# A change to a kernel

A Trainium2 kernel in raw Bass. Each change is traced through the code before it is run; then its result is given, and at the end why.

## The inputs

From the reference program:

~~~python
D_MODEL = 1024
BATCH = 1
SEQ = 512
DEPTH = 2
N_MIXERS = 2
HEAD_DIM = 128
N_MAIN_HEADS = 12
N_MEM_HEADS = 4
N_MEM = 256
INNER = (N_MAIN_HEADS + N_MEM_HEADS) * HEAD_DIM
MAIN_W = N_MAIN_HEADS * HEAD_DIM
MEM_W = N_MEM_HEADS * HEAD_DIM
RET_KEY_DIM = HEAD_DIM // 2
BLOCK_Q = 128
RET_CHUNK = 128
ROPE_BASE = 10000.0
EPS = 1e-6
NEG = -1e30
FOX_IN = 3 * MAIN_W + N_MAIN_HEADS + MEM_W + INNER
RET_IN = 2 * N_MAIN_HEADS * RET_KEY_DIM + MAIN_W + MEM_W + INNER
N_FOX = len(range(0, DEPTH, N_MIXERS))
N_RET = len(range(1, DEPTH, N_MIXERS))
DEPTH_2 = 1
CHUNK = 64
CONV_A_GROUPS = 8
CONV_A_GROUP_DIM = D_MODEL // 16
CONV_A_DIM = CONV_A_GROUPS * CONV_A_GROUP_DIM
CONV_A_WIDTH = 3
DN_HEADS = 4
DN_HEAD_DIM = D_MODEL // 8
DN_DIM = DN_HEADS * DN_HEAD_DIM
DN_CONV_WIDTH = 4
MIX_DIM = CONV_A_DIM + DN_DIM
IN_PROJ_DIM = 3 * CONV_A_DIM + 4 * DN_DIM + 2 * DN_HEADS
N_GROUPS = 4
EXPERTS_PER_GROUP = 8
N_EXPERTS = N_GROUPS * EXPERTS_PER_GROUP
TOP_K = 2
def setup_inputs(seed=0):
    out = dict(first_inputs(seed))
    for name, value in second_inputs(seed + 1).items():
        if name != "x":
            out[name + "_2"] = value
    return out
def setup_inputs(seed=0):
    import zlib
    import numpy as np
    out = dict(_drawn_inputs(seed))
    spreads = {}
    factors = {'mem_norm_g': 6.966}
    for name, (base, spread) in spreads.items():
        noise = np.random.default_rng([zlib.crc32(name.encode()), seed]).standard_normal(out[name].shape)
        drawn = base * np.exp(spread * noise) if base else spread * noise
        out[name] = __import__('jax').numpy.asarray(drawn.astype(out[name].dtype))
    for name, factor in factors.items():
        out[name] = (out[name] * factor).astype(out[name].dtype)
    return out
~~~

## The kernel

This version passes the check below. Parts that the changes do not touch are left out, as marked.

~~~python
import concourse.bass as bass
from concourse import mybir
from contextlib import ExitStack
F32 = mybir.dt.float32
F32R = mybir.dt.float32r
I32 = mybir.dt.int32
ALU = mybir.AluOpType
ACT = mybir.ActivationFunctionType
AX = mybir.AxisListType
P = 128
S = 512
D = 1024
# ... lines 13 to 23 left out
C_ID, C_ONE, C_TRI, C_STRI, C_CM, C_CMT, C_PERM, C_BD, C_LVL = [P * n for n in range(9)]
NLVL = 7
C_END = C_LVL + NLVL * P
# ... lines 27 to 33 left out
CAP = 64
# ... lines 35 to 117 left out
        for half in range(2):
            panel(kind, 2, layer=2, half=half)
    for half in range(2):
        for kind in ("ah", "ac", "ab"):
            panel(kind, 2, layer=2, half=half)
    for half in range(2):
# ... lines 124 to 127 left out
def panel_weights(pn, g):
    L, kind = pn["layer"], pn["kind"]
    if kind == "o":
        r0 = MAIN_W + 256 * pn["g"] if pn["g"] < 2 else 256 * (pn["g"] - 2)
        return g["w_out"][L][r0:r0 + 256].reshape(2, P, D)
    if kind == "o2":
        return g["w_out_2"][0][256 * pn["g"]:256 * pn["g"] + 256].reshape(2, P, D)
    width = 256
    if kind in ("kmT", "vm"):
        w, cols = g["w_mem_kv"][pn["src"]], [256 * pn["half"] + (MEM_W if kind == "vm" else 0)]
    elif L == 2:
        w = g["w_in_2"][0]
        cols = [S * ("ah", "ab", "ac", "cq", "ck", "cv", "gz").index(kind) + 256 * pn["half"]]
# ... lines 141 to 156 left out
def packed_panel(np, pn, g):
    rows = panel_weights(pn, g)
    return np.concatenate([np.concatenate(r, axis=1) if isinstance(r, list) else r for r in rows], axis=1)
def program(nc, A, out):
# ... lines 161 to 211 left out
    with ExitStack() as ctx:
# ... lines 213 to 223 left out
        cst, o_c = at("cst", [P, C_END])
# ... lines 225 to 285 left out
        def half(a, l, odd):
            return a.rearrange("p (q two w) -> p q two w", two=2, w=1 << l)[:, :, odd, :]
        def half4(a, odd):
            return a.rearrange("p (h n two) -> p h n two", n=64, two=2)[:, :, :, odd]
        lo_a, _ = at("lo_a", [P, 4, 256], offset=o_gbc)
        lo_b, _ = at("lo_b", [P, 4, 256], offset=o_f)
        def lt_odd(l):
            return (lo_a, lo_b)[l % 2]
        def cols_key(l, c):
            return 8 * l - 14 + c
        def cols_turn(l, c):
# ... lines 297 to 302 stand in the diff
        T_, _ = at("T", [P, 4, S], offset=o_hT)
        TT, _ = at("TT", [P, 4, S], offset=o_hT + 8192)
        U, _ = at("U", [P, 4, S], offset=o_hT + 16384)
        LT, _ = at("LT", [P, 4, S], offset=o_hT + 24576)
        nw, iT, ob = T_, LT, gk
        SS, _ = at("SS", [P, 2, S], offset=o_hT + 16384)
        vnw, _ = at("vnw", [P, 2, S], offset=o_hT + 16384 + 4096)
        yb_hi, _ = at("yb_hi", [P, 4, S], F32R, offset=o_hT)
        yb_lo, _ = at("yb_lo", [P, 4, S], F32R, offset=o_hT + 8192)
        vecs = st_[:, 140:140 + V_END]
        rowc = st_[:, 205:205 + R_END]
# ... lines 314 to 406 left out
        PJ = [ctx.enter_context(nc.psum_tensor(f"PJ{i}", [P, D], F32)) for i in range(2)]
        PB = [ctx.enter_context(nc.psum_tensor(f"PB{i}", [P, S], F32)) for i in range(4)]
        PS, PT, PO = PB[0:2], PB[2], PB[3]
        def sem(name):
            return ctx.enter_context(nc.semaphore(name))
# ... lines 412 to 463 left out
        g_tr, g_vn, g_kg, g_D, g_dT, g_kk, g_LT, g_col, g_umm, g_uc, g_tmm, g_tup = [
            sem(n) for n in ("g_tr", "g_vn", "g_kg", "g_D", "g_dT", "g_kk", "g_LT", "g_col", "g_umm", "g_uc", "g_tmm",
                             "g_tup")]
# ... lines 467 to 469 left out
        g_tt, g_T, g_kr = sem("g_tt"), sem("g_T"), sem("g_kr")
# ... lines 471 to 498 left out
        ident = cst[:, C_ID:C_ID + P]
# ... lines 500 to 518 left out
        def _(sp):
            sp.dma_start(xn[:], A["mem"].rearrange("(t p) d -> p t d", p=P)).then_inc(s_mem, 16)
            sp.dma_start(cst[:, C_ID:C_ID + P], A["cst"][:, C_ID:C_ID + P]).then_inc(s_id, 16)
            kv_back = [n for n, pn in enumerate(panels) if pn["layer"] == 1][0]
            for n, pn in enumerate(panels):
# ... lines 524 to 534 left out
                if n == 4:
                    sp.dma_start(cst[:, C_ONE:], A["cst"][:, C_ONE:]).then_inc(s_cst, 16)
                    sp.dma_start(wn_raw[:], A["wn"].rearrange("(k p) n -> p k n", p=P)).then_inc(s_const, 16)
                    sp.dma_start(fb, A["rows"].broadcast_to([P, 20])).then_inc(s_const, 16)
                    sp.dma_start(vecs, A["vecs"]).then_inc(s_const, 16)
                    sp.dma_start(rowc, A["rowc"].broadcast_to([P, R_END])).then_inc(s_const, 16)
# ... lines 541 to 587 left out
        def _(pool):
            pool.dma_start(gbc[:], A["gains"][2:3, :].broadcast_to([P, D])).then_inc(s_gain, 16)
            for L in range(2):
# ... lines 591 to 594 left out
                pool.dma_start(gbx[:], A["gains"][L:L + 1, :].broadcast_to([P, D])).then_inc(s_gx, 16)
# ... lines 596 to 611 left out
            pool.dma_start(gbc[:], A["gains"][6:7, :].broadcast_to([P, D])).then_inc(s_gain, 16)
            pool.wait_ge(s_read, NUNIT)
            pool.dma_start(gbx[:], A["gains"][3:4, :].broadcast_to([P, D])).then_inc(s_gx, 16)
# ... lines 615 to 619 left out
            pool.wait_ge(g_umm, 4 * (NLVL - 1))
            pool.dma_start(gbc[:], A["gains"][4:5, :].broadcast_to([P, D])).then_inc(s_gain, 16)
# ... lines 622 to 653 left out
            pool.dma_start(g_end[:], A["gains"][5:6, :].broadcast_to([P, D])).then_inc(s_gain, 16)
# ... lines 655 to 667 left out
        def _(act):
# ... lines 669 to 676 left out
            def split_hi(n, j):
# ... lines 678 to 683 left out
                act.activation(w_hi[:, n % SPLIT, j * w:(j + 1) * w], w_raw[:, n % RAW, j * w:(j + 1) * w],
                               ACT.Copy).then_inc(hi_done, 1)
# ... lines 686 to 704 left out
            def norm_hi(n):
                kind, nt = NORMS[n]
                dst = mT_hi if kind == "mem" else hT_hi
                for q in range(2 * nt):
                    t, hf = q // 2, q % 2
                    act.wait_ge(n_tr, 2 * tiles_before[n] + q + 1)
                    act.activation(dst[:, 4 * hf:4 * hf + 4, t * P:(t + 1) * P],
                                   PB[q % 4][:].rearrange("p (a b) -> p a b", a=4), ACT.Copy).then_inc(n_hi, 1)
            def narrow_out(n, w):
                act.wait_ge(nr_mm, n + 1)
                act.activation(nT[0:w, :], PB[1][0:w, :], ACT.Copy).then_inc(nr_sb, 1)
# ... lines 716 to 720 left out
            def forget_out():
                act.wait_ge(f_cum, 1)
                act.activation(negc[:], PB[1][0:NMAIN, :], ACT.Copy, scale=-1.0).then_inc(f_sc, 1)
            def slot(k, layer):
# ... lines 725 to 729 left out
                if in_layer(k - 1, layer) and units[k - 1]["kind"] != "ret":
# ... lines 731 to 734 left out
                    act.activation(pT[:, (k - 1) % 2, 0:un["w"]], PT[:, 0:un["w"]], ACT.Copy).then_inc(t_copied, 1)
# ... lines 736 to 747 left out
            def evacuate(s):
                st = steps[s]
                L, kind, c, pj = st["layer"], st["kind"], st["c"], PJ[s % 2]
# ... lines 751 to 753 left out
                if kind in ("cq", "ck", "cv"):
# ... lines 755 to 759 left out
                    act.activation(sg[:, m % 2, 3:3 + S], pj[:, 0:S], ACT.Copy).then_inc(freed_act, 1)
                    return
                if kind == "ah":
                    if st["half"]:
                        act.wait_ge(q_fin, 9 + c)
                    act.activation(hb[:, c, :], pj[:, 0:S], ACT.Copy).then_inc(freed_act, 1)
                    return
                if kind == "gz":
                    act.wait_ge(freed_dve, z_freed[tz_before[s] - 1])
                    act.wait_ge(si_done, 12)
                    act.activation(tz2[:], pj[:, 0:S], ACT.Tanh, scale=0.5).then_inc(tz_ready, 1)
                    return
                if kind == "kmT":
                    m = 2 * st["half"] + c
                    dst = kvS[:, m * NM:(m + 1) * NM] if st["src"] else kmT[:, m, :]
                    act.activation(dst, pj[:, 0:NM], ACT.Copy).then_inc(freed_act, 1)
                    return
                if kind == "vm":
                    hs = slice(256 * st["half"], 256 * st["half"] + 256)
                    m = NMEM * NM + c * MEM_W
                    dst = kvS[:, m + hs.start:m + hs.stop] if st["src"] else vm[:, c, hs]
                    act.activation(dst, pj[:, 0:256], ACT.Copy).then_inc(freed_act, 1)
# ... lines 782 to 785 left out
                if kind == "z":
                    if tz_before[s]:
                        act.wait_ge(freed_dve, z_freed[tz_before[s] - 1])
                    act.activation(tz[:], pj[:, 0:S], ACT.Tanh, scale=0.5).then_inc(tz_ready, 1)
# ... lines 790 to 793 left out
                if kind == "q":
                    act.activation(qT[:, g % 2, c, :], pj[:, 0:S], ACT.Copy).then_inc(freed_act, 1)
                elif kind == "k":
                    act.activation(kT[:, g % 2, c, :], pj[:, 0:S], ACT.Copy).then_inc(freed_act, 1)
                elif kind == "v":
                    act.activation(v[:, g % 2, 2 * c:2 * c + 2, :].rearrange("p a b -> p (a b)"), pj[:, 0:S],
                                   ACT.Copy).then_inc(freed_act, 1)
                elif kind == "rqk":
                    act.activation((qT, kT)[c][:, g % 2, 1, :], pj[:, 0:S], ACT.Copy,
# ... lines 803 to 822 left out
            def roots(s):
                rs_ = root_group(s)
                for r in rs_:
                    act.wait_ge(q_sum, r + 9)
                    link(act.activation(sq2[:, r % 4, :], PJ[norm_steps[r] % 2][:, S:2 * S], ACT.Ln,
# ... lines 828 to 841 left out
            def decay_out():
# ... lines 843 to 845 left out
                act.activation(gT[:], PB[1][0:4, :], ACT.Copy).then_inc(d_sc, 1)
# ... lines 847 to 856 left out
            def delta_net():
                act.wait_ge(g_kk, 1)
                act.activation(half4(TT[:].rearrange("p c n -> p (c n)"), 0),
                               half4(ident, 0).broadcast_to([P, 16, 64]), ACT.Copy).then_inc(g_col, 1)
                for c in range(4):
                    act.wait_ge(g_tr, c + 1)
                    act.activation(vn[:, c, :], PJ[c // 2][:, (c % 2) * S:(c % 2 + 1) * S], ACT.Copy,
                                   scale=0.5).then_inc(g_vn, 1)
                def first_T(c):
                    act.wait_ge(g_tt, c + 1)
                    act.activation(T_[:, c, :], PB[c][:], ACT.Copy).then_inc(g_T, 1)
                def key_rows(c):
                    act.wait_ge(g_tr, 5 + c)
                    act.activation(kg[:, c, :], PJ[c // 2][:, (c % 2) * S:(c % 2 + 1) * S],
                                   ACT.Copy).then_inc(g_kr, 1)
# ... lines 872 to 879 left out
                for l in range(1, NLVL):
                    if l == 2:
                        act.activation(gbr, gbr, ACT.Exp).then_inc(g_eg, 1)
                    if l < NLVL - 1:
                        act.wait_ge(g_LT, 4)
                        for c in range(4):
                            if l >= 3:
                                act.wait_ge(g_umm, 4 * (l - 2) + c + 1)
                            act.activation(lt_odd(l + 1)[:, c, :].rearrange("p (q w) -> p q w", w=2 << l),
                                           half(LT[:, c, :], l + 1, 1), ACT.Copy).then_inc(g_col, 1)
                        for c in range(4):
# ... lines 891 to 901 stand in the diff
                key_sums(0)
                key_sums(1)
                for c in range(4):
                    if c in (1, 2):
                        key_sums(c + 1)
                    act.wait_ge(g_omm, c + 1)
                    act.activation(ob[:, :, c * P:(c + 1) * P], PJ[1][:, S:2 * S].rearrange("p (h n) -> p h n", h=4),
                                   ACT.Copy).then_inc(g_oe, 1)
                act.wait_ge(g_oe, 4)
                for h in range(4):
                    act.activation(ky[:, h, :], ob[:, h, :], ACT.Square).then_inc(y_sq, 1)
# ... lines 913 to 918 left out
            def y_high(h):
                act.wait_ge(y_t, h + 1)
                act.activation(yb_hi[:, h, :], gz[:, h, :], ACT.Copy).then_inc(y_sd, 1)
# ... lines 922 to 951 left out
            def tile_hi(n, t):
                dst = rT_hi if n == 6 else hT_hi
                for hf in range(2):
                    act.wait_ge(n_tr, 2 * (tiles_before[n] + t) + hf + 1)
                    act.activation(dst[:, 4 * hf:4 * hf + 4, t * P:(t + 1) * P],
                                   tile_bank(n, t, hf)[:].rearrange("p (a b) -> p a b", a=4),
                                   ACT.Copy).then_inc(n_hi, 1)
# ... lines 959 to 965 left out
            for s, st in enumerate(steps):
# ... lines 967 to 1009 left out
                if s == narrow_step - 3:
                    act.wait_ge(s_const, 64)
                    act.activation(wn_hi[:], wn_raw[:], ACT.Copy).then_inc(s_wn, 1)
# ... lines 1013 to 1027 left out
            def router_logits_out(t):
                ts = slice(t * P, (t + 1) * P)
                act.wait_ge(nr_mm, 3 + t)
                act.activation(nT[0:36, ts], (PB[1], PJ[0])[t % 2][0:36, ts], ACT.Copy).then_inc(nr_sb, 1)
# ... lines 1032 to 1034 left out
            act.dma_start(toks[:], A["toks"].broadcast_to([P, S])).then_inc(s_tok, 16)
# ... lines 1036 to 1039 left out
            def x_copy_act(buf, bank=PB[0][:]):
                return act.activation(xT[:, buf, 0:4, :].rearrange("p a b -> p (a b)"), bank, ACT.Copy)
            def tanh_half(i):
                return act.activation(th[:, i, :], PJ[0][:, S * i:S * i + 256], ACT.Tanh, scale=0.5)
            def mT_copy(i):
                return act.activation(mT[:, i, :], PJ[1][:, S * i:S * i + 256], ACT.Copy)
            def y_copy(i):
                return act.activation(yh[:, i, :], PJ[1][:, S * i:S * i + S], ACT.Copy)
# ... lines 1048 to 1056 left out
            for e in range(NE + 1):
# ... lines 1058 to 1072 left out
                if e == 0:
                    act.wait_ge(r_x1, 1)
                    act.activation(xs[:, 1, 0:S], PB[2][:], ACT.Copy).then_inc(r_xc, 1)
# ... lines 1076 to 1101 left out
            act.activation(x[:, 0, :], xs[:, 1, :], ACT.Copy, scale=rstd[:, 0:1]).then_inc(f_out, 1)
        @block.vector
        def _(dve):
# ... lines 1105 to 1163 left out
            def forget_in():
                dve.wait_ge(f_mm, 1)
                dve.tensor_tensor(logf.rearrange("p (t h) -> p t h", t=NT),
                                  PB[0][:, 0:48].rearrange("p (t h) -> p t h", t=NT),
                                  fb[:, 0:NMAIN].unsqueeze(1).broadcast_to([P, NT, NMAIN]),
                                  ALU.add).then_inc(f_dve, 1)
# ... lines 1170 to 1246 left out
            def rotate(s):
# ... lines 1248 to 1254 left out
                dve.tensor_tensor(rt[:], PJ[s % 2][:, S:2 * S], rope[:, 1, :], ALU.mult).then_inc(freed_dve, 1)
# ... lines 1256 to 1258 left out
                dve.tensor_tensor(buf[:, 0, :], rt[:], buf[:, 1, :], ALU.add).then_inc(rot_done, 1)
            def evacuate(s):
                st = steps[s]
                kind, c, pj = st["kind"], st["c"], PJ[s % 2]
                if kind == "z":
# ... lines 1264 to 1266 left out
                    dve.scalar_tensor_tensor(zs[:, st["g"] % 2, c, :], tz[:], 1.0, pj[:, 0:S],
                                             ALU.add, ALU.mult).then_inc(freed_dve, 1)
                elif kind == "gz":
                    dve.wait_ge(tz_ready, tz_before[s] + 1)
                    y = gz[:, 2 * st["half"] + c, :]
                    dve.scalar_tensor_tensor(y, tz2[:], 1.0, pj[:, 0:S], ALU.add, ALU.mult).then_inc(freed_dve, 1)
# ... lines 1273 to 1278 left out
                elif kind == "ac":
# ... lines 1280 to 1282 left out
                    dve.tensor_tensor(sg[:, c, 3:3 + S], pj[:, 0:S], hb[:, c, :], ALU.mult).then_inc(freed_dve, 1)
                    dve.wait_ge(freed_dve, st["freed"][1])
                    conv(hb[:, c, :], sg[:, c, 1:], V_ACONV + 3 * m, 3, a_h)
                elif kind == "ab":
                    dve.wait_ge(mm_done, s + 1)
                    dve.wait_ge(a_h, norm_steps.index(s) - 7)
                    dve.tensor_tensor(hb[:, c, :], pj[:, 0:S], hb[:, c, :], ALU.mult).then_inc(freed_dve, 1)
                elif kind in ("o", "o2"):
# ... lines 1291 to 1293 left out
                    dve.tensor_tensor(x[:, c, :], x[:, c, :], pj[:], ALU.add).then_inc(freed_dve, 1)
            def conv(dst, src, w0, width, done):
                link(dve.tensor_scalar(dst, src[:, 0:S], vecs[:, w0:w0 + 1], None, ALU.mult))
                for j in range(1, width):
                    ins = dve.scalar_tensor_tensor(dst, src[:, j:j + S], vecs[:, w0 + j:w0 + j + 1], dst,
                                                   ALU.mult, ALU.add)
# ... lines 1300 to 1302 left out
            def silu(s):
                if s in conv_steps:
# ... lines 1305 to 1307 left out
                    dve.scalar_tensor_tensor(y, tz2[:], 1.0, y, ALU.add, ALU.mult).then_inc(si_done, 1)
# ... lines 1309 to 1330 left out
            def decay_in():
# ... lines 1332 to 1334 left out
                dve.tensor_tensor(ba[:, :, 4:8], raw[:, :, 4:8],
                                  fb[:, NMAIN + 4:NMAIN + 8].unsqueeze(1).broadcast_to([P, 4, 4]),
                                  ALU.add).then_inc(d_dve, 1)
            def decay_logs():
                dve.wait_ge(d_sc, 1)
                link(dve.tensor_scalar(bexp, bexp, 1.0, None, ALU.add))
                link(dve.reciprocal(beta, bexp))
                link(dve.tensor_scalar(nbeta, beta, -1.0, None, ALU.mult))
                link(dve.scalar_tensor_tensor(c4(lg), ba[:, :, 4:8], 0.0, c4(aabs), ALU.max, ALU.add))
                link(dve.tensor_tensor(c4(lg), c4(lg), nea.unsqueeze(1).broadcast_to([P, 4, 4]), ALU.mult))
# ... lines 1345 to 1357 left out
            def per_head(col, c):
                return col[:, 4 * c:4 * c + 4].unsqueeze(2).broadcast_to([P, 4, P])
            def decay_mask(c):
                dve.tensor_tensor(heads(DT[:, c, :]), gbr[:, :, c * P:(c + 1) * P],
                                  cst[:, C_CMT:C_CMT + P].unsqueeze(1).broadcast_to([P, 4, P]),
                                  ALU.add).then_inc(g_D, 1)
# ... lines 1364 to 1366 left out
            def pj_(c):
                return PJ[c // 2][:, (c % 2) * S:(c % 2 + 1) * S]
            def delta_net():
                one = half4(ident, 1).broadcast_to([P, 4, 64])
                first = half4(cst[:, C_LVL:C_LVL + P], 1).broadcast_to([P, 4, 64])
                for c in range(4):
                    dve.wait_ge(g_kk, c + 1)
                    dve.tensor_tensor(LT[:, c, :], PB[c][:], dTb[:, c, :], ALU.mult).then_inc(g_LT, 1)
                    dve.wait_ge(g_LT, c + 1)
                    link(dve.tensor_tensor(half4(TT[:, c, :], 1), half4(LT[:, c, :], 1), first, ALU.mult))
                    dve.tensor_tensor(half4(TT[:, c, :], 1), half4(TT[:, c, :], 1), one, ALU.add).then_inc(g_tup, 1)
                for j in held:
                    split_lo(steps[gdn_step - 1]["panel"] + 2, j)
# ... lines 1380 to 1397 stand in the diff
                        link(dve.tensor_tensor(heads(kd[:, c, :]), heads(kg[:, c, :]), per_head(edk, c), ALU.mult))
                        dve.tensor_tensor(heads(kg[:, c, :]), heads(kg[:, c, :]), per_head(bexp, c),
                                          ALU.mult).then_inc(g_kg, 1)
                for c in range(4):
                    dve.wait_ge(g_imm, c + 1)
                    dve.tensor_tensor(iT[:, c, :], PB[c][:], DT[:, c, :], ALU.mult).then_inc(g_iT, 1)
                def new_values(c):
                    dve.wait_ge(g_vmm, c + 1)
                    dve.tensor_tensor(heads(vnw[:, c % 2, :]), heads(PJ[0][:, (c % 2) * S:(c % 2 + 1) * S]),
                                      per_head(beta, c), ALU.mult).then_inc(g_vne, 1)
                def decayed_queries(c):
# ... lines 1409 to 1411 left out
                for c in range(4):
# ... lines 1413 to 1416 left out
                    if c < 3:
                        dve.wait_ge(g_smm, c + 1)
                        if c == 0:
                            dve.tensor_copy(SS[:, 1, :], PJ[1][:, 0:S]).then_inc(g_se, 1)
                            decayed_queries(3)
                        else:
# ... lines 1423 to 1425 left out
                            dve.tensor_tensor(new, new, PJ[1][:, 0:S], ALU.add).then_inc(g_se, 1)
# ... lines 1427 to 1608 left out
            dve.tensor_tensor(F["E"], F["E0"], F["E1"], ALU.add).then_inc(r_E, 1)
# ... lines 1610 to 1682 left out
            def add_tile(n, t, banks):
# ... lines 1684 to 1686 left out
                for c in range(2):
                    xc = x[:, t, c * S:(c + 1) * S]
                    dve.tensor_tensor(xc, xc, banks[c][:], ALU.add).then_inc(c_add, 1)
            def sum_banks(t):
                return PB[0:2] if t % 2 == 0 else PB[2:4]
            def table_out():
                dve.wait_ge(r_ix, 32)
                for par in range(2):
                    rows = slice(par * CAP, par * CAP + CAP)
                    dve.tensor_copy(ix2[rows, :], ix[rows, par:NE:2, 0]).then_inc(r_i2, 1)
# ... lines 1697 to 1750 left out
            with dve.register("dve_nov") as r:
                dve.reg_load(r, ov[0:1, NOV:NOV + 1])
                with dve.If(dve.snap(r) > 0):
                    with dve.Fori(0, NOV) as b:
# ... lines 1755 to 1774 left out
                        for t in range(NT):
                            dve.wait_ge(c_mm, b * 4 + (4 * NPAIR + t + 1))
                            dve.wait_ge(c_add, b * 8 + (8 * NPAIR - 8 + 2 * t + 2))
                            for c in range(2):
                                xc = x[:, t, c * S:(c + 1) * S]
                                dve.tensor_tensor(xc, xc, PB[c][:], ALU.add).then_inc(c_add, 1)
# ... lines 1781 to 1791 left out
        def _(pe):
# ... lines 1793 to 1836 left out
            def products(s, middle):
                st = steps[s]
                kind, c, n = st["kind"], st["c"], st["panel"]
                pj = PJ[s % 2]
# ... lines 1841 to 1855 left out
                elif kind == "vm":
                    wh, wl = w_view(n, KD)
                    for k in range(KD):
                        last = mm3(pe, pj[:, 0:256], (mT_hi[:, k, c * P:(c + 1) * P], mT_lo[:, k, c * P:(c + 1) * P]),
                                   (wh[:, k, :], wl[:, k, :]), k == 0, k == KD - 1)
                elif kind == "v":
                    wh, wl = w_view(n, KD)
                    for a in range(2):
                        t = 2 * c + a
                        for k in range(KD):
                            last = mm3(pe, pj[:, 256 * a:256 * a + 256],
                                       (hT_hi[:, k, t * P:(t + 1) * P], hT_lo[:, k, t * P:(t + 1) * P]),
                                       (wh[:, k, :], wl[:, k, :]), k == 0, k == KD - 1)
                elif kind == "o2":
# ... lines 1870 to 1877 left out
                    for hf in range(2):
                        for k in range(2):
                            last = mm3(pe, pj[:, hf * S:(hf + 1) * S],
# ... lines 1881 to 1883 left out
                elif kind == "o":
# ... lines 1885 to 1888 left out
                    for hf in range(2):
                        for k in range(2):
                            last = mm3(pe, pj[:, hf * S:(hf + 1) * S],
# ... lines 1892 to 1928 left out
            def transposes(k):
# ... lines 1930 to 1933 left out
                for a in range(un["w"] // P):
                    last = pe.transpose(PT[:, a * P:(a + 1) * P], sc[:, k % 2, a * P:(a + 1) * P], ident)
# ... lines 1936 to 1957 left out
            def slot(k, layer):
# ... lines 1959 to 1964 left out
                if in_layer(k - 3, layer) and units[k - 3]["kind"] == "ret" and units[k - 3]["i"] == NT - 1:
# ... lines 1966 to 1970 left out
                    pe.matmul(PT[:], cst[:, C_ONE:C_ONE + P], sq[:], start=True, stop=True).then_inc(ms_done, 1)
            def decay_sums():
                pe.wait_ge(d_dve, 2)
                pe.matmul(PB[0][:, 0:16], cst[:, C_TRI:C_TRI + P], lg, start=True, stop=True)
                for c in range(4):
                    last = pe.matmul(PB[1][0:4, c * P:(c + 1) * P], gs[:, 96 + 4 * c:100 + 4 * c],
                                     cst[:, C_TRI:C_TRI + P], start=True, stop=True)
                last.then_inc(d_cum, 1)
            def sums(s):
                if s in norm_steps:
# ... lines 1981 to 1990 left out
                    pe.matmul(PJ[s % 2][:, S:2 * S], cst[:, C_BD:C_BD + P], sq2[:, r % 4, :],
                              start=True, stop=True).then_inc(q_sum, 1)
            def head_roots(s):
                for h in bc_heads(s):
# ... lines 1995 to 1997 left out
                    pe.matmul(PB[2 + h % 2][:], ident[0:8, h:h + 1].broadcast_to([8, P]), rrow[:],
                              start=True, stop=True).then_inc(q_sum, 1)
            def delta_net():
                H4 = [slice(h * P, (h + 1) * P) for h in range(4)]
                def pj_(c, h):
                    return PJ[c // 2][:, (c % 2) * S + h * P:(c % 2) * S + (h + 1) * P]
                pe.wait_ge(q_fin, 12)
                for c in range(4):
                    cs = slice(c * P, (c + 1) * P)
                    for h in range(4):
                        last = pe.matmul(PB[c][:, H4[h]], gk[:, h, cs], gk[:, h, cs], start=True, stop=True)
                    last.then_inc(g_kk, 1)
                pe.wait_ge(freed_dve, steps[gdn_step - 1]["freed"][1])
                for c in range(4):
                    for h in range(4):
                        last = pe.transpose(pj_(c, h), gv[:, h, c * P:(c + 1) * P], ident)
                    last.then_inc(g_tr, 1)
                def first_level(c):
                    pe.wait_ge(g_col, 1)
                    pe.wait_ge(g_tup, c + 1)
                    for h in range(4):
                        last = pe.transpose(PB[c][:, H4[h]], TT[:, c, H4[h]], ident)
                    last.then_inc(g_tt, 1)
                def key_rows(c):
                    pe.wait_ge(g_vn, c + 1)
                    for h in range(4):
# ... lines 2024 to 2029 stand in the diff
                        pe.wait_ge(g_T, c + 1)
                    else:
                        pe.wait_ge(g_tup, n + 1)
                        pe.wait_ge(g_col, cols_key(l, c))
                    for h in range(4):
                        if l == 1:
# ... lines 2036 to 2061 stand in the diff
                key_rows(0)
                first_level(1)
                key_rows(1)
                u_product(1, 0)
                first_level(2)
                key_rows(2)
                key_rows(3)
                u_product(1, 1)
                first_level(3)
                u_product(1, 2)
                u_product(1, 3)
                pe.wait_ge(g_kr, 4)
                for l in range(1, NLVL):
# ... lines 2075 to 2081 left out
                for c in range(4):
                    cs = slice(c * P, (c + 1) * P)
                    for h in range(4):
                        last = pe.matmul(PB[c][:, H4[h]], gk[:, h, cs], gq[:, h, cs], start=True, stop=True)
                    last.then_inc(g_imm, 1)
                def value_product(c):
                    bank = PJ[0][:, (c % 2) * S:(c % 2 + 1) * S]
                    pe.wait_ge(g_T, 4 * NLVL + c - 3)
# ... lines 2090 to 2092 left out
                    for h in range(4):
                        last = pe.matmul(bank[:, H4[h]], TT[:, c, H4[h]], vn[:, c, H4[h]], start=True, stop=(c == 0))
                        if c:
                            last = pe.matmul(bank[:, H4[h]], nw[:, c, H4[h]], SS[:, c % 2, H4[h]],
                                             start=False, stop=True)
                    last.then_inc(g_vmm, 1)
                def w_product(c):
                    pe.wait_ge(g_T, 4 * NLVL + c - 3)
                    pe.wait_ge(g_kg, c + 1)
                    pe.wait_ge(g_iT, c + 1)
                    for h in range(4):
                        last = pe.matmul(PB[c][:, H4[h]], kg[:, c, H4[h]], TT[:, c, H4[h]], start=True, stop=True)
                    last.then_inc(g_nmm, 1)
                def state_product(c):
                    pe.wait_ge(g_vne, c + 1)
                    if c == 0:
                        pe.wait_ge(g_T, 4 * NLVL - 1)
                    if c < 3:
                        for h in range(4):
                            last = pe.matmul(PJ[1][:, H4[h]], kd[:, c, H4[h]], vnw[:, c % 2, H4[h]],
                                             start=True, stop=True)
                        last.then_inc(g_smm, 1)
                def out_product(c):
                    cs = slice(c * P, (c + 1) * P)
                    bank = PJ[1][:, S:2 * S]
                    pe.wait_ge(g_iT, c + 1)
                    if c == 0:
                        pe.wait_ge(g_T, 4 * NLVL)
# ... lines 2121 to 2123 left out
                    for h in range(4):
                        if c:
                            pe.matmul(bank[:, H4[h]], SS[:, c % 2, H4[h]], gq[:, h, cs], start=True, stop=False)
                        last = pe.matmul(bank[:, H4[h]], vnw[:, c % 2, H4[h]], iT[:, c, H4[h]],
# ... lines 2128 to 2140 left out
            def y_sums():
                for h in range(4):
                    pe.wait_ge(y_sq, h + 1)
                    pe.matmul(PB[h][:], cst[:, C_ONE:C_ONE + P], ky[:, h, :], start=True, stop=True).then_inc(y_ms, 1)
            def tile_transpose(n, t):
# ... lines 2146 to 2150 left out
                if n == 5:
                    for hf in range(2):
                        if t or hf:
                            pe.wait_ge(n_lo, 2 * tiles_before[5] + max(2 * t + hf - 2, 0))
                        for a in range(4):
                            k = 4 * hf + a
                            last = pe.transpose(tile_bank(n, t, hf)[:, a * P:(a + 1) * P],
                                                xn_t(n, t)[:, k * P:(k + 1) * P], ident)
# ... lines 2159 to 2163 left out
                for hf in range(2):
                    if t >= back:
                        pe.wait_ge(n_lo, 2 * (tiles_before[n] + t - back) + hf + 1)
                    for a in range(4):
                        k = 4 * hf + a
                        last = pe.transpose(tile_bank(n, t, hf)[:, a * P:(a + 1) * P],
                                            xn_t(n, t)[:, k * P:(k + 1) * P], ident)
                    last.then_inc(n_tr, 1)
            def router_logits(t):
                ts = slice(t * P, (t + 1) * P)
                pe.wait_ge(n_lo, 2 * (tiles_before[6] + t + 1))
                for k in range(KD):
                    last = mm3(pe, (PB[1], PJ[0])[t % 2][0:36, ts], (wn_hi[:, k, N_R:N_R + 36], wn_lo[:, k, N_R:N_R + 36]),
                               (rT_hi[:, k, ts], rT_lo[:, k, ts]), k == 0, k == KD - 1)
                last.then_inc(nr_mm, 1)
            def router_columns(t):
                pe.wait_ge(nr_sb, 3 + t)
                return pe.transpose(PB[0][:, 36 * t:36 * t + 36], nT[0:36, t * P:(t + 1) * P], ident[0:36, 0:36])
            pe.wait_ge(s_id, 16)
            keep_clock(PB[0], 20)
            for s, st in enumerate(steps):
# ... lines 2185 to 2224 left out
                if s >= 1 and steps[s - 1]["kind"] == "rqk":
                    pe.wait_ge(rr_ready, rope_no(s - 1) + 1)
                    pe.matmul(PJ[(s - 1) % 2][:, S:2 * S], cst[:, C_PERM:C_PERM + P],
# ... lines 2228 to 2270 left out
            def gate_up_panel(j, n, i, buf, half):
                w = m_slot(n)
                for kk in range(2):
                    k = 2 * j + kk
                    for c in range(2):
                        last = pe.matmul(PJ[0][c * CAP:(c + 1) * CAP, S * i:S * i + S],
                                         xT[:, buf, k, half * CAP:(half + 1) * CAP],
                                         w[:, kk * D + c * S:kk * D + (c + 1) * S], start=(k == 0), stop=(k == KD - 1))
                return last
            def hidden_transpose(i):
                for c in range(2):
                    last = pe.transpose(PJ[1][:, S * i + c * P:S * i + (c + 1) * P], mid[:, i, c * P:(c + 1) * P], ident)
                return last
            def down_panel(j, n, i):
                w = m_slot(n)
                for kk in range(2):
                    for c in range(2):
                        last = pe.matmul(PJ[1][c * CAP:(c + 1) * CAP, S * i:S * i + S],
# ... lines 2289 to 2292 left out
            def combine(n, t, banks, experts):
                parts = [(i, y) for i in experts for y in (yh, yl)]
                for m, (i, y) in enumerate(parts):
                    for c in range(2):
                        rows = slice(c * CAP, (c + 1) * CAP)
                        last = pe.matmul(banks[c][:], G[rows, i, t * P:(t + 1) * P], y[rows, i, :],
# ... lines 2299 to 2432 left out
def constants(np):
    f = np.float32
    i, j = np.arange(P)[:, None], np.arange(P)[None, :]
    perm = np.zeros((P, P), f)
    for b in (0, 64):
        for n in range(32):
            perm[b + 32 + n, b + n] = -1
            perm[b + n, b + 32 + n] = 1
    parts = [np.eye(P), np.ones((P, P)), i <= j, i < j, np.where(j <= i, 0, NEG), np.where(i <= j, 0, NEG),
             perm, i // 64 == j // 64]
    for l in range(NLVL):
        s = 1 << l
        m = (i // (2 * s) == j // (2 * s)) & (i // s % 2 == 0) & (j // s % 2 == 1)
# ... lines 2446 to 2452 stand in the diff
    cst = np.concatenate([np.asarray(p, f) for p in parts], axis=1)
    inv = (1.0 / (f(10000.0) ** (np.arange(32, dtype=f) / f(32)))).astype(f)
    ang = (np.arange(S, dtype=f)[None, :] * inv[:, None]).astype(f)
    rope = np.stack([np.tile(np.cos(ang), (4, 1)), np.tile(np.sin(ang), (4, 1))]).astype(f)
    lg = np.log1p(-np.exp2(-5.0 - np.arange(NMAIN)))
    dist = np.arange(S)[None, None, :] - np.arange(P)[:, None, None]
    decay = np.where(dist >= 0, np.exp(lg[None, :, None] * np.maximum(dist, 0)), 0).astype(f)
    return cst, rope, decay
def kernel(**inputs):
    import numpy as np
    import concourse.bacc as bacc
    from concourse.bass_utils import run_bass_kernel_spmd
    def vec(name, n):
        a = np.asarray(inputs[name])
        return a.reshape(-1, n, P).transpose(2, 1, 0).reshape(P, -1)
    g = {k: np.asarray(a) for k, a in inputs.items()}
    gu = np.stack([g["w_gate_2"][0], g["w_up_2"][0]], axis=2).reshape(NE, 4, 2, P, 2, 2, FF // 2)
    dn = g["w_down_2"][0].reshape(NE, 2, 2, P, D)
    cst, rope, decay = constants(np)
    arrays = {
        "x": g["x"][0], "mem": g["mem"][0],
        "w_all": np.stack([packed_panel(np, pn, g) for pn in make_schedule()[0]]),
        "w_moe": np.concatenate([gu.transpose(0, 1, 3, 2, 5, 4, 6).reshape(NE, 4, P, PANEL),
                                 dn.transpose(0, 1, 3, 2, 4).reshape(NE, 2, P, PANEL)], axis=1),
        "gains": np.concatenate([g["norm_g"], g["mem_norm_g"][None], g["mix_norm_g_2"], g["ffn_norm_g_2"],
                                 g["final_norm_g_2"][None], g["final_norm_g"][None]]),
        "wn": np.concatenate([g["fox_w_in"][0][:, 3 * MAIN_W:3 * MAIN_W + NMAIN], g["w_in_2"][0][:, 3584:3592],
                              g["router_group_w_2"][0], g["router_expert_w_2"][0]], axis=1),
        "rows": np.concatenate([g["fox_b_f"], g["dn_a_log_2"], g["dn_dt_bias_2"]], axis=1),
        "vecs": np.concatenate([vec("dn_conv_w_2", 12), vec("conv_a_w_2", 4), vec("conv_a_norm_g_2", 4),
                                vec("dn_norm_g_2", 1)], axis=1),
        "cst": cst, "rope": rope, "decay": decay, "toks": np.arange(S, dtype=np.float32)[None],
        "rowc": np.concatenate([np.arange(NG, 0, -1), np.arange(EPG, 0, -1), np.arange(NE),
                                ]).astype(np.float32)[None],
    }
    arrays = {k: np.ascontiguousarray(a) for k, a in arrays.items()}
# ... lines 2489 to 2500 left out
~~~

## The check

Each version is built for the chip and then run in the instruction-level simulator with its race detector on. The run must end, and the outputs must be finite and agree with the reference within bounds. A version can fail by a data race, a semaphore race, a deadlock, NaN or inf, wrong values, a read of memory that it has not written, or a refusal by the build. The simulator fills memory that was never written with NaN and refuses most reads of bytes that still belong to an earlier tile. The race detector takes semaphore waits and drains, with what follows from them, as order. Queue order serves between TensorE's matmuls and transposes, except in the row-tile case below; on another engine it does not order a compute instruction's write after an earlier compute instruction's read, whatever the distance. It also counts as data races, when nothing orders them, two engines on one PSUM bank and 32-partition quadrant, reads included; two matmuls from different row tiles of one tiling mode into one bank and quadrant; and two Pool instructions in which different Q7 cores both read or both write the same 16 partitions, the cores being counted from each operand's start partition. A wait on an engine's compute instruction covers its earlier compute instructions. Most reads of SBUF or PSUM bytes last written under another tensor's name are refused, padding included.

## Change 1, to the kernel above

~~~diff
--- before.py
+++ after.py
@@ -297,6 +297,11 @@
             return 8 * l - 2 + c
         def heads64(a):
             return a.rearrange("p (h n) -> p h n", n=64)
+        def even_cols(a, l):
+            return a.rearrange("p (a b q two w) -> p a b q two w", a=2, b=2, two=2, w=1 << l)[:, :, :, :, 0, :]
+        def parity_banks(pj, c, l):
+            return pj.rearrange("p (b z a n) -> p b z a n", b=2, z=4, a=2)[:, :, c % 2, :, :].rearrange(
+                "p b a (q w) -> p a b q w", w=1 << l)
         gs, _ = at("gs", [P, 512], offset=top[0])
         toks, _ = at("toks", [P, S], offset=top[0])
         nT, _ = at("nT", [36, S], offset=top[0])
@@ -891,11 +896,13 @@
                             act.wait_ge(g_tup, 4 * l + c + 1)
                             act.activation(U[:, c, 256:S].rearrange("p (q w) -> p q w", w=2 << l),
                                            half(T_[:, c, :], l + 1, 1), ACT.Copy).then_inc(g_col, 1)
-                    rows = 64 if l < NLVL - 1 else P
                     for c in range(4):
                         act.wait_ge(g_tt, 4 * l + c + 1)
-                        act.activation(TT[0:rows, c, :], PJ[c // 2][0:rows, (c % 2) * S:(c % 2 + 1) * S],
-                                       ACT.Copy).then_inc(g_T, 1)
+                        bank = PJ[c // 2][:, (c % 2) * S:(c % 2 + 1) * S]
+                        if l < NLVL - 1:
+                            act.activation(TT[:, c, 0:256], bank[:, 256:S], ACT.Copy).then_inc(g_T, 1)
+                        else:
+                            act.activation(TT[:, c, :], bank, ACT.Copy).then_inc(g_T, 1)
                 def key_sums(c):
                     act.wait_ge(g_nmm, c + 1)
                     act.activation(nw[:, c, :], PB[c][:], ACT.Copy).then_inc(g_nw, 1)
@@ -1380,18 +1387,22 @@
                 dve.wait_ge(d_sc, 3)
                 link(dve.tensor_scalar(bexp, egn, -1.0, None, ALU.mult))
                 for l in range(1, NLVL):
-                    rows = P if l == 1 else 64
-                    m = cst[0:rows, C_LVL + l * P:C_LVL + l * P + 64].unsqueeze(1).broadcast_to([rows, 4, 64])
+                    n = 4 if l == 1 else 2
+                    m = cst[:, C_LVL + l * P:C_LVL + l * P + 64].unsqueeze(1).broadcast_to([P, n, 64])
                     for c in range(4):
                         dve.wait_ge(g_umm, 4 * (l - 1) + c + 1)
-                        dve.tensor_tensor(heads64(U[0:rows, c, 0:256]), heads64(PB[c][0:rows, 0:256]), m,
+                        dve.tensor_tensor(heads64(U[:, c, 0:64 * n]), heads64(PB[c][:, 0:64 * n]), m,
                                           ALU.mult).then_inc(g_uc, 1)
                     for c in range(4):
                         dve.wait_ge(g_tup, 4 * (l - 1) + c + 1)
                         dve.wait_ge(g_tmm, 4 * (l - 1) + c + 1)
-                        dve.tensor_tensor(half(T_[:, c, :], l, 0), half(T_[:, c, :], l, 0),
-                                          pj_(c)[:, 0:256].rearrange("p (q w) -> p q w", w=1 << l),
-                                          ALU.add).then_inc(g_tup, 1)
+                        if l == 1:
+                            dve.tensor_tensor(half(T_[:, c, :], l, 0), half(T_[:, c, :], l, 0),
+                                              pj_(c)[:, 0:256].rearrange("p (q w) -> p q w", w=1 << l),
+                                              ALU.add).then_inc(g_tup, 1)
+                        else:
+                            dve.tensor_tensor(even_cols(T_[:, c, :], l), even_cols(T_[:, c, :], l),
+                                              parity_banks(PJ[c // 2][:], c, l), ALU.add).then_inc(g_tup, 1)
                     if 2 <= l < NLVL - 1:
                         c = l - 2
                         dve.wait_ge(g_kr, c + 1)
@@ -2024,6 +2035,7 @@
                         last = pe.transpose(pj_(c, h), gk[:, h, c * P:(c + 1) * P], ident)
                     last.then_inc(g_tr, 1)
                 H64 = [slice(h * 64, (h + 1) * 64) for h in range(4)]
+                ROWS = H64[0:2]
                 def u_product(l, c):
                     n = 4 * (l - 1) + c
                     if l == 1:
@@ -2036,26 +2048,31 @@
                             last = pe.matmul(PB[c][:, H64[h]], LT[:, c, H4[h]], half(T_[:, c, H4[h]], l, 0),
                                              start=True, stop=True)
                         else:
-                            last = pe.matmul(PB[c][0:64, H64[h]], lt_odd(l)[:, c, H64[h]],
+                            last = pe.matmul(PB[c][ROWS[h % 2], H64[h // 2]], lt_odd(l)[:, c, H64[h]],
                                              half(T_[:, c, H4[h]], l, 0), start=True, stop=True)
                     last.then_inc(g_umm, 1)
                 def level_product(l, c):
                     n = 4 * (l - 1) + c
-                    rows = P if l == 1 else 64
                     pe.wait_ge(g_T, n + 1)
                     pe.wait_ge(g_uc, n + 1)
                     for h in range(4):
-                        last = pe.matmul(PJ[c // 2][:, (c % 2) * S + h * 64:(c % 2) * S + (h + 1) * 64],
-                                         TT[0:rows, c, H4[h]], U[0:rows, c, H64[h]], start=True, stop=True)
+                        if l == 1:
+                            last = pe.matmul(PJ[c // 2][:, (c % 2) * S + h * 64:(c % 2) * S + (h + 1) * 64],
+                                             TT[:, c, H4[h]], U[:, c, H64[h]], start=True, stop=True)
+                        else:
+                            o = h % 2 * S + c % 2 * P + h // 2 * 64
+                            last = pe.matmul(PJ[c // 2][:, o:o + 64], TT[ROWS[h % 2], c, H4[h // 2]],
+                                             U[ROWS[h % 2], c, H64[h // 2]], start=True, stop=True)
                     last.then_inc(g_tmm, 1)
                 def turn(l, c):
-                    pe.wait_ge(g_tup, 4 * l + c + 1)
                     if l < NLVL - 1:
+                        pe.wait_ge(g_tup, 4 * l + c + 1)
                         pe.wait_ge(g_col, cols_turn(l, c))
-                    for h in range(4):
-                        if l < NLVL - 1:
-                            last = pe.transpose(pj_(c, h)[0:64, :], U[:, c, 256 + h * 64:256 + (h + 1) * 64], ident)
-                        else:
+                        for i in range(2, 4):
+                            last = pe.transpose(pj_(c, i), U[:, c, H4[i]], ident)
+                    else:
+                        pe.wait_ge(g_tup, 4 * l + (c | 1) + 1)
+                        for h in range(4):
                             last = pe.transpose(pj_(c, h), T_[:, c, H4[h]], ident)
                     last.then_inc(g_tt, 1)
                 first_level(0)
@@ -2446,7 +2463,7 @@
         if l:
             m = m.T.reshape(P, -1, 2, s)[:, :, 0, :].reshape(P, 64)
         if l > 1:
-            m = np.concatenate([m.reshape(-1, 2, s, 64)[:, 1].reshape(64, 64), np.zeros((64, 64), bool)])
+            m = np.tile(m.reshape(-1, 2, s, 64)[:, 1].reshape(64, 64), (2, 1))
         if l:
             m = np.concatenate([m, np.zeros((P, 64), bool)], axis=1)
         parts.append(m)
~~~

### Trace

1. The diff, hunk by hunk.
 - Two views are added: `even_cols` over `T_` and `parity_banks` over `PJ`.
 - ACT's turned copy goes from 64 rows by 512 columns to 128 rows by 256 columns, read from columns 256:512 of bank `c % 2` of `PJ[c // 2]`. The last level stays whole.
 - DVE masks `PB[c]` on all partitions, two blocks of 64 for l >= 2. Its add then reads `parity_banks(PJ[c // 2][:], c, l)`.
 - `ROWS` is added, the two 64-partition halves.
 - `u_product` for l >= 2 puts head h in partitions `ROWS[h % 2]`, columns `H64[h // 2]`, of `PB[c]`.
 - `level_product` for l >= 2 contracts 64 rows and writes `PJ[c // 2][:, o:o + 64]`.
 - `turn` does two 128x128 transposes into `pj_(c, 2)` and `pj_(c, 3)`. At the last level it waits for `4 * l + (c | 1) + 1`.
 - The level mask is tiled twice instead of padded with zeros.

2. Is the packing of heads consistent? U columns 256:512 hold heads 0 to 3, 64 columns each, so `H4[2]` holds heads 0 and 1. Transposed, head 0 lands on rows 0-63 and head 1 on rows 64-127. `H4[3]` does the same for heads 2 and 3. After the copy, head h of TT is at `ROWS[h % 2]`, `H4[h // 2]`, which is what `level_product` reads. U from DVE sits at `ROWS[h % 2]`, `H64[h // 2]`, as `u_product` placed it. The mask has the same 64 rows in both halves. Indices agree.

3. Does the add read the right columns? `o = h % 2 * S + c % 2 * P + h // 2 * 64`. For c=1, h=3: 512+128+64 = 704. In `parity_banks` b=1, z=1, a=1 gives 512+128+64 = 704. In `even_cols` a=1, b=1 is column 384, head 3. The values match. The z values used are 0 and 1, columns 0-255 of each bank, clear of the transposes at 256-511.

4. Is the operand legal? The PSUM view reduces to strides 64, 512 and a run of 64, so three free dims. The T_ view merges to two. It has one PSUM input, fp32. The Trainium skill names three 3-D patterns for tensor_tensor, and these fit once merged. Row starts 0 and 64 are valid tile positions.

5. Do different row tiles meet in one bank? For l >= 2, h even contracts partitions 0-63 and goes to bank 0 of `PJ[c // 2]`; h odd contracts 64-127 and goes to bank 1. Row tile 0 therefore stays in bank 0 and row tile 64 in bank 1, for c=0 and c=1 alike. `u_product` contracts all 128 rows. That rule is kept.

6. What did the split cost? Before, chunk c used only its own bank, `(c % 2) * S`. Now chunks 0 and 1 both write both banks of `PJ[0]`, and chunks 2 and 3 both banks of `PJ[1]`. So every reader of chunk 0 shares a bank with the writes of chunk 1.

7. Is DVE's add of chunk 0 ordered against `level_product(l, 1)`? At l=2, DVE waits `g_tup` >= 5 and `g_tmm` >= 4*1+0+1 = 5, then reads columns 0-127 of both banks of `PJ[0]`. `g_tmm` reaches 5 at the last matmul of chunk 0. `level_product(2, 1)` waits `g_T` >= 6 and `g_uc` >= 6, then writes columns 128-255 of the same two banks.

 `g_uc` 6 comes from the masking of chunk 1, in a DVE loop that precedes the adds of level 2, so it says nothing about the add of chunk 0. `g_T` 6 is ACT's copy of loop l=1, behind `g_tt` and `g_tup` of level 1 (5 to 8). Neither names `g_tup` 9, the end of that add. So PE may write bank 0 or 1 while DVE reads it, in the same quadrants. The Trainium skill on PSUM says disjoint columns of one bank and quadrant still collide, between any two engines.

8. Does PE's call order close it? The loop body is left out. `u_product(l + 1, c)` waits `g_tup` >= 4l+c+1, so a call of `u_product(3, 0)` between the products of chunks 0 and 1 would order this pair. The changed `turn` gives a hint: before the last level it waits only for its own chunk's add, although chunk 1's add also reads bank 0. At the last level, which has no next `u_product`, it waits with `c | 1`. That fits all `u_product` calls standing between the level products and the turns. At l=6 there is no next `u_product` at all, so `level_product(6, 1)` has only the waits of step 7's kind: `g_T` >= 22 and `g_uc` >= 22, against the add that ends at `g_tup` 25. Only a turn placed between could wait for that, and the new `c | 1` would make `turn(6, 0)` wait for 26, the add of chunk 1, which needs `level_product(6, 1)` first; so no turn can stand there. On the printed waits the pair is open at l=6.

9. ACT's copies, the second place. `level_product(2, 0)` waits `g_T` >= 5, the copy of chunk 0 in loop 1. Its heads 1 and 3 write bank 1 of `PJ[0]`. ACT's next copy, chunk 1 (`g_T` 6), reads columns 256-511 of that bank. Its `g_uc` >= 5 leads back to `u_product(2, 0)`, whose `cols_key(2, 0)` = 2 is the lt_odd copy made before ACT's turned copies. Chunk 1's copy is not covered. A second open pair, at l=2 and, by the same count, up to l=6.

10. Other waits. The final `turn(6, c)` writes the whole bank c%2, and `4 * l + (c | 1) + 1` covers both adds of the pair. No semaphore count changes: each loop still increments once per chunk. `g_T`, `g_tt`, `g_umm` and `g_tmm` keep their totals, so the printed waits stay reachable.

11. Weighing. Layout, masks, row tiles and counts hold, so values should be right in a lucky schedule. The fault forecast is a PSUM bank conflict: PE's level products for one chunk against DVE's add, or ACT's copy, of the other chunk in the pair. The detector works from waits, and none of the printed waits orders these, so it should report on this version whatever the timing. Left-out lines in PE's loop are the only doubt.

Verdict before the run: it fails with a data race (chance of passing: 6 in 100).

### Result

The version failed with a data race.

~~~text
PsumBankConflict: PSUM bank conflict (core 0): PE WRITE(PJ0) and the earlier Activation READ(PJ0) both use PSUM bank 1, partitions 0-31, and nothing orders them: the earlier instruction is Activation instruction #703 and engine PE is only synchronized with Activation instructions through #702.
Prior Instruction I-3281 : ACT Activation wait:S[g_tt]>=6 out=[dt.float32@TT_110_set+512:[[2048, 128], [1, 256]]] in=[dt.float32@PJ0_set+768:[[1024, 128], [1, 256]], 0, 1, 0] func=ActivationFunctionType.Copy  update:S[g_T]++1
Current Instruction I-14198 :  PE Matmult out=[dt.float32@PJ0_set+512:[[1024, 128], [1, 64]]] in=[dt.float32@U_111_set+131072:[[2048, 64], [1, 64]], dt.float32@TT_110_set+131072:[[2048, 64], [1, 128]]] start_tensor_calc=True stop_tensor_calc=True tile_size=(64, 128) tile_position=(64, 0) 
~~~

## Trying a fix

Step 9 found it: Activation #703, waiting `g_tt` >= 6, is chunk 1's copy from `PJ0`+768; the Matmult to `PJ0`+512 from row tile 64 is `level_product(2, 0)`, head 1. The repair needs pairwise `g_T` waits, plus step 7's `g_tup` order and an explicit pair wait in `turn`.

~~~diff
--- before.py
+++ after.py
@@ -2054,5 +2054,7 @@
                 def level_product(l, c):
                     n = 4 * (l - 1) + c
-                    pe.wait_ge(g_T, n + 1)
+                    pe.wait_ge(g_T, (n | 1) + 1)
+                    if l > 1 and c % 2:
+                        pe.wait_ge(g_tup, 4 * l + c)
                     pe.wait_ge(g_uc, n + 1)
                     for h in range(4):
@@ -2067,5 +2069,5 @@
                 def turn(l, c):
                     if l < NLVL - 1:
-                        pe.wait_ge(g_tup, 4 * l + c + 1)
+                        pe.wait_ge(g_tup, 4 * l + (c | 1) + 1)
                         pe.wait_ge(g_col, cols_turn(l, c))
                         for i in range(2, 4):
~~~

Both ACT copies of a pair now precede either chunk's products, and the odd chunk's products follow the even chunk's add. The turns follow both adds, which also keeps ACT's copies off DVE's reads. No increment changes. `g_tup` >= 4l + c needs only the preceding chunk's product, so that wait should not deadlock. The pairwise turn wait relies on both products standing before the turns, which is likely from the last level. A hidden conflict elsewhere is the remaining risk. Chance of passing: 88 in 100.

The patched version passed the check.

The run bears out the `g_T` cause. The added `g_tup` waits were not tested alone, and the pass was not on a chip. The patch cures the fault. Above l = 1 the shared banks need an order within a pair, and the patch adds one, whether or not the left-out loop already gave part of it; at l = 1, where chunks keep separate banks, its paired wait in `turn` adds unneeded order. "needs only the preceding chunk's product" is false: DVE's masking loop, before the adds, also waits for all four `g_umm`. Products standing before turns was a guess at left-out lines. The pass bears it out within each pair: `turn(l, 0)` now waits for the odd chunk's add, which needs `level_product(l, 1)`, so a turn placed before that product would have hung.

## Why change 1 failed

The deciding rule stands in the check's text and in the Trainium skill on PSUM: two engines on one bank and quadrant conflict even at disjoint columns. Before the change each chunk wrote only its own bank, so `n + 1`, its own copy, was enough. The skill says a chip raises `PSUM_COLLISION` and corrupts reads when the accesses overlap, so a chip is exposed too; not run.

The trace in hindsight. Step 9 decided it, and the message prints its pair.

Step 7's pair, DVE's add against the product of the next chunk, is not named by the message. The patched version closes it through the wait for `g_tup` >= 4l + c before each odd chunk's products above level 1. Step 8 partly guessed at the call order in PE's left-out loop, and the result does not settle that guess.

To carry over. When a change spreads one chunk's PSUM writes over a bank that another chunk's readers use, recount every wait on those readers for both chunks of the pair, even where the columns stay disjoint.
